# A change to a kernel

A Trainium2 kernel in raw Bass. Each change is traced through the code before it is run; then its result is given, and at the end why.

## The inputs

From the reference program:

~~~python
D_MODEL = 1024
BATCH = 1
SEQ = 256
DEPTH = 2
M_HEADS = 4
M_HEAD_DIM = 128
M_WIDTH = M_HEADS * M_HEAD_DIM
M_CHUNK = 128
CONV_WIDTH = 4
A_HEADS = 8
A_HEAD_DIM = 64
A_WIDTH = A_HEADS * A_HEAD_DIM
MOBA_BLOCK = 256
MOBA_TOPK = 3
Q_CHUNK = 16
REL_BUCKETS = 32
REL_MAX_DIST = 1024
D_FF_DENSE = 2816
N_EXPERTS = 8
TOP_K = 2
D_FF_EXPERT = 3584
N_DENSE = (DEPTH + 1) // 2
N_MOE = DEPTH // 2
EPS = 1e-6
IN_SIZES = (M_WIDTH, M_WIDTH, M_WIDTH, M_WIDTH, M_HEADS, M_HEADS, A_WIDTH, A_WIDTH, A_WIDTH, D_MODEL, D_MODEL)
IN_WIDTH = sum(IN_SIZES)
kernel_name = 'hybrid_mlstm_moba_moe_block'
_drawn_inputs = setup_inputs
def setup_inputs(seed: int = 0) -> dict:
    key = jax.random.key(seed)
    ks = jax.random.split(key, 24)
    f32 = jnp.float32
    def w(k, shape, fan_in):
        return jax.random.normal(k, shape, f32) * (fan_in ** -0.5)
    def gain(k, shape):
        return 1.0 + 0.05 * jax.random.normal(k, shape, f32)
    return {
        'x': jax.random.normal(ks[0], (BATCH, SEQ, D_MODEL), f32),
        'rel_bias': 0.1 * jax.random.normal(ks[1], (REL_BUCKETS, A_HEADS), f32),
        'mix_norm_g': gain(ks[2], (DEPTH, D_MODEL)),
        'w_in': w(ks[3], (DEPTH, D_MODEL, IN_WIDTH), D_MODEL),
        'conv_w': w(ks[4], (DEPTH, CONV_WIDTH, 2 * M_WIDTH), CONV_WIDTH),
        'conv_b': 0.02 * jax.random.normal(ks[5], (DEPTH, 2 * M_WIDTH), f32),
        'igate_b': 0.1 * jax.random.normal(ks[6], (DEPTH, M_HEADS), f32),
        'fgate_b': 3.0 + 3.0 * jax.random.uniform(ks[7], (DEPTH, M_HEADS), f32),
        'mlstm_norm_g': gain(ks[8], (DEPTH, M_WIDTH)),
        'q_norm_g': gain(ks[9], (DEPTH, A_HEAD_DIM)),
        'k_norm_g': gain(ks[10], (DEPTH, A_HEAD_DIM)),
        'w_branch_a': w(ks[11], (DEPTH, M_WIDTH, D_MODEL), M_WIDTH),
        'w_branch_b': w(ks[12], (DEPTH, A_WIDTH, D_MODEL), A_WIDTH),
        'w_out': w(ks[13], (DEPTH, D_MODEL, D_MODEL), D_MODEL),
        'ffn_norm_g': gain(ks[14], (DEPTH, D_MODEL)),
        'dense_w_gate': w(ks[15], (N_DENSE, D_MODEL, D_FF_DENSE), D_MODEL),
        'dense_w_up': w(ks[16], (N_DENSE, D_MODEL, D_FF_DENSE), D_MODEL),
        'dense_w_down': w(ks[17], (N_DENSE, D_FF_DENSE, D_MODEL), D_FF_DENSE),
        'router_w': w(ks[18], (N_MOE, D_MODEL, N_EXPERTS), D_MODEL),
        'expert_w_gate': w(ks[19], (N_MOE, N_EXPERTS, D_MODEL, D_FF_EXPERT), D_MODEL),
        'expert_w_up': w(ks[20], (N_MOE, N_EXPERTS, D_MODEL, D_FF_EXPERT), D_MODEL),
        'expert_w_down': w(ks[21], (N_MOE, N_EXPERTS, D_FF_EXPERT, D_MODEL), D_FF_EXPERT),
    }
def setup_inputs(seed=0):
    import zlib
    import numpy as np
    out = dict(_drawn_inputs(seed))
    spreads = {}
    factors = {'igate_b': 64.0, 'q_norm_g': 4.535, 'k_norm_g': 3.655}
    for name, (base, spread) in spreads.items():
        noise = np.random.default_rng([zlib.crc32(name.encode()), seed]).standard_normal(out[name].shape)
        drawn = base * np.exp(spread * noise) if base else spread * noise
        out[name] = jnp.asarray(drawn.astype(out[name].dtype))
    for name, factor in factors.items():
        out[name] = (out[name] * factor).astype(out[name].dtype)
    return out
~~~

## The kernel

This version passes the check below. Parts that the changes do not touch are left out, as marked.

~~~python
from contextlib import ExitStack
import concourse.bass as bass
from concourse import mybir
F32 = mybir.dt.float32
F32R = mybir.dt.float32r
I32 = mybir.dt.int32
ALU = mybir.AluOpType
ACT = mybir.ActivationFunctionType
AX = mybir.AxisListType.X
P = 128
D = 1024
KT = D // P
S = 256
A = S // P
NL = 2
MH, MD = 4, 128
AH, AD = 8, 64
# ... lines 18 to 20 left out
NE, FE = 8, 3584
EPS = 1e-6
NEG = -1e30
UNIT, PIECE = 2048, 1024
RAW = 6
RING = 14
# ... lines 27 to 29 left out
COLS = 512
MIX = 60
FFD = FD // COLS * 12 + 6
FFE = FE // COLS * 12
FOUR_PARTS = 12
M0 = [0, MIX + FFD]
DN0 = MIX
EX0 = 2 * MIX + FFD
SHORT = EX0 - FOUR_PARTS
UNITS = FFE // 2
assert SHORT % PARTS == 0 and FOUR_PARTS % EXPERT_PARTS == 0 and FFE % EXPERT_PARTS == 0 and UNITS % RING == 0 and FD % COLS == 256
ROUNDS = 2
THIRD, UNUSED = ROUNDS * NE, ROUNDS * NE + 1
# ... lines 43 to 53 stand in the diff
Q0, K0, V0, O0, G0 = 0, MW, 2 * MW, 3 * MW, 4 * MW
AQ0 = G0 + 2 * MH
GA0 = AQ0 + 3 * AW
CHUNK_COLS = [Q0, K0, V0, O0, AQ0, AQ0 + AW, AQ0 + 2 * AW] + [GA0 + COLS * i for i in range(4)]
NCH = len(CHUNK_COLS)
IDENT, TRIU, STRICT, LAST, CAUSAL, IOTA, ONES, IOTA_NARROW = range(8)
R_MIXG, R_FFNG, R_CONVW, R_CONVB, R_MNG, R_QG, R_KG = 0, 16, 32, 96, 112, 120, 122
NVEC = 124
BT = 384
def ffn_order(widths):
    order, at = [], 0
    n = len(widths)
    for c in range(n + 1):
        for kind, cc in (("gate", c), ("up", c), ("down", c - 1)):
# ... lines 68 to 72 left out
def expert_chunks(n):
# ... lines 74 to 78 left out
    order, at = [], 0
    for kind, c in kinds:
        pieces = KT if kind in ("gates", "ups") else 4
        order.append((kind, c, at, pieces))
        at += pieces
# ... lines 84 to 97 stand in the diff
    out = [(kind, "four", k) for k in range(KT) for kind in ("gate", "up")]
    out += [(kind, "two", i) for i in range(KT // 2) for kind in ("gate", "up")]
    out += [unit for c in FOUR for unit in down(c)]
    out += [(kind, "single", i) for i in range(KT // 4) for kind in ("gate", "up")]
    return out + [unit for c in TWO + (SINGLE,) for unit in down(c)]
def is_narrow(j):
    return j == 0 or j % 2 == 1
def wide_before(j):
    return j // 2 - 1
def narrow_before(j):
    return (j + 1) // 2
DENSE_W = [COLS] * (FD // COLS) + [FD % COLS]
EXPERT_W = [COLS] * (FE // COLS)
def program(nc, x_in, rel_bias, mix_norm_g, w_in, conv_w, conv_b, igate_b, fgate_b, mlstm_norm_g,
            q_norm_g, k_norm_g, w_branch_a, w_branch_b, w_out, ffn_norm_g, dense_gate, dense_up, dense_down,
            router_w, expert_gate, expert_up, expert_down, consts, bucket_hot, bucket_mask, bias_rows, out):
    with ExitStack() as ctx:
        def sb(name, shape, dt=F32):
            return ctx.enter_context(nc.sbuf_tensor(name, shape, dt))
        def sem(name):
            return ctx.enter_context(nc.semaphore(name))
# ... lines 119 to 124 stand in the diff
        split_of.close()
        once_parts = sb("once_parts", [P, EXPERT_PARTS, UNIT])
# ... lines 127 to 133 stand in the diff
        pair_count = sb("pair_count", [P, 1], I32)
        experts = sb("experts", [P, JOBS], I32)
# ... lines 136 to 155 left out
        def mb(name, shape, dt=F32):
            return mix.enter_context(nc.sbuf_tensor(name, shape, dt))
# ... lines 158 to 162 left out
        ga = mb("ga", [P, A, D])
# ... lines 164 to 167 left out
        def fb(name, shape, dt=F32):
            return ffn.enter_context(nc.sbuf_tensor(name, shape, dt))
# ... lines 170 to 173 left out
        ffn.close()
        halves_of.close()
# ... lines 176 to 187 stand in the diff
        ex_lo = eb("ex_lo", [P, 2, 4, P], F32R)
        once_acts = once_of.enter_context(nc.sbuf_tensor("once_acts", [P, UNIT], F32))
        once_of.close()
        ex_act = eb("ex_act", [P, 2, COLS])
        y_lo = once_of.enter_context(nc.sbuf_tensor("y_lo", [P, COLS], F32R))
        once_of.close()
        act_narrow = eb("act_narrow", [P, 2, 4, P])
# ... lines 195 to 201 stand in the diff
        pair_pick = eb("pair_pick", [P, A, P + NARROW])
        eb("over_conv_in", [P, 200])
        plan = eb("plan", [P, 576])
        x_narrow = eb("x_narrow", [P, KT, NARROW])
        moe.close()
        keys, gates = [table[:, :, i, :] for i in range(2)]
        gated = rbc[:].rearrange("p (a t) -> p a t", a=A)
        wide_lo = jT_lo[:].rearrange("p k t -> p (k t)")
# ... lines 210 to 235 left out
        pA = ctx.enter_context(nc.psum_tensor("pA", [P, 4, 512], F32))
        pB = ctx.enter_context(nc.psum_tensor("pB", [P, 4, 512], F32))
# ... lines 238 to 251 left out
        B0, B1, B2, B3 = [pA[:, i, :] for i in range(4)]
        B4, B5, B6, B7 = [pB[:, i, :] for i in range(4)]
        def sum_bank(a, half):
            return (B0, B4, B6, B7)[2 * half + a]
        e_loaded = [sem(f"e_loaded{r}") for r in range(RING)]
        RAW_RING = tuple(range(1, RAW + 1))
        w_loaded = [e_loaded[RAW_RING[(u - EX0 // 2) % RAW]] for u in range(RAW)]
        loaded_before = [0] * RING
# ... lines 260 to 265 stand in the diff
                 "vec_zero", "vec_psum", "vec_ready", "brow_psum", "brow_ready", "pads_ready",
# ... lines 267 to 271 left out
                 "haT_psum", "haT_hi_done", "haT_lo_done", "qkn_sq", "qkn_ss", "qkn_rms", "qkn_ready", "qaT_psum",
# ... lines 273 to 314 stand in the diff
            return unit_slot(u, first)[:, PIECE * h:PIECE * (h + 1)]
# ... lines 316 to 319 left out
        def halves_slot(m):
# ... lines 321 to 323 left out
            n = m % PARTS if m < SHORT else (m - SHORT) % EXPERT_PARTS
# ... lines 325 to 341 stand in the diff
                eng.wait_ge(once_loaded[g], (32 if in_halves(u, True) else 16) * (use + 1))
            else:
                n = ring_of_first[u]
                eng.wait_ge(e_loaded[n % RING], loaded_before[n % RING] + 16 * (n // RING + 1))
# ... lines 346 to 350 left out
        assert sum(n for kind, c, at, n in expert_order) == FFE and len(EXPERT_W) % 2 == 1
# ... lines 352 to 361 left out
        def chunk_turns(order):
# ... lines 363 to 367 left out
            last = max(c for kind, c in at_of if kind == "down")
# ... lines 369 to 388 left out
        def n_bank(c):
            return (B0, B1, B4, B5, B6, B7, B3)[c]
        def n_gate(c):
            return slice(NARROW * (c % 2), NARROW * (c % 2) + NARROW)
        def n_up(c):
            return slice(NARROW - NARROW * (c % 2), P - NARROW * (c % 2))
        def n_turn_bank(p):
            return (B0, B1)[p % 2]
        def spaced(bank):
# ... lines 398 to 413 stand in the diff
            for a in range(A):
                sp.dma_start(x[:, a, :], x_in[0, P * a:P * (a + 1), :]).then_inc(s[f"in_x{a}"], 16)
            rows = [(R_FFNG, ffn_norm_g.rearrange("l (k p) -> (l k) p", p=P)),
# ... lines 417 to 419 left out
            def other_constants():
                sp.dma_start(cst[:, 1:8, :], blocks[:, 1:8, :]).then_inc(s["in_rows"], 16)
# ... lines 422 to 465 left out
            def first_free(kind, k):
                if kind == "toep":
                    sp.wait_ge(s["obT_lo_done"], 2 * NL)
# ... lines 469 to 477 stand in the diff
                    sp.wait_ge(s["n_used"], units[0] + 1)
                elif name == "low":
# ... lines 480 to 515 stand in the diff
                def wide_source(kind, c, q):
                    if kind == "down":
                        return down[:, c:c + 1, PIECE * q:PIECE * (q + 2)], 1
                    w = gate if kind in ("gate", "gates") else up
# ... lines 520 to 536 stand in the diff
                            dst = unit_half(u, h, True)
                            part_of = src[:, :, PIECE * h:PIECE * (h + 1)] if k == 1 else src[:, k // 2 * h:k // 2 * (h + 1), :]
                            sp.dma_start(dst.rearrange("p (k n) -> p k n", k=max(k // 2, 1)), part_of)\
                                .then_inc(once_loaded[once[u][0]], 16)
                        continue
                    dst = unit_slot(u, j == 0).rearrange("p (k n) -> p k n", k=k)
                    if j == 0 and u in once:
# ... lines 544 to 550 stand in the diff
                expert(sp.value_load(experts[0:1, j:j + 1], min_val=0, max_val=NE - 1), j)
            for layer in range(NL):
# ... lines 553 to 561 left out
                for half in range(2):
                    k_major(w_branch_a[layer], u + half, COLS * half, COLS)
# ... lines 564 to 570 stand in the diff
                        load(u + 4 + 2 * i + half, wv[:, 4 * i:4 * i + 4, COLS * half:COLS * (half + 1)], 4)
# ... lines 572 to 574 left out
            rounds = load_pair_count(sp)
# ... lines 576 to 580 left out
            for a in range(A):
                for half in range(2):
                    sp.wait_ge(s["summed" if half else "last_added"], a + 1)
                    cols = slice(512 * half, 512 * (half + 1))
# ... lines 585 to 587 left out
        def _(g):
# ... lines 589 to 613 left out
        PAIR = P + NARROW
# ... lines 615 to 629 left out
        def _(pe):
# ... lines 631 to 981 left out
            NCX = len(EXPERT_W)
# ... lines 983 to 1009 left out
            def turn_gated(bank, rows):
# ... lines 1011 to 1027 stand in the diff
                    if part:
                        pe.wait_ge(s["y_lo_done"], 2 * n + 2)
                    for half in range(2):
                        rows = slice(NARROW * half, NARROW * (half + 1))
                        ins = mm(banks[half], spread[rows, kind, a, :], (y_lo if part else y_hi)[rows, 0:512],
                                 start=part == 0 and (start or half == 0), stop=True, skip_group_check=True)
                        if part:
                            ins.then_inc(s["scatter_psum"], 1)
            def job(j, w):
                pe.wait_ge(s["n_x_ready"], w + 4)
                pe.wait_ge(s["spread_ready"], j + 1)
                for kind, c, at, n in expert_order:
# ... lines 1040 to 1054 left out
                    for q in range(n):
# ... lines 1056 to 1076 left out
                        if at + q in (14, 22):
                            a = (14, 22).index(at + q)
                            pe.wait_ge(s["spread_ready"], j + 1)
                            if a:
                                pe.wait_ge(s["added"], 4 * j - 2)
                            scatter_narrow(j - 1, a, (B6, B7))
                        if at + q == 71:
# ... lines 1084 to 1108 stand in the diff
                    for kind in ("gate", "up"):
# ... lines 1110 to 1130 stand in the diff
                        ins = turn(n_turn_bank(p)[:, P * q:P * (q + 1)], ex_act[:, p % 2, P * q:P * (q + 1)], q == 0)
# ... lines 1132 to 1143 stand in the diff
                                         halves_[h][:, COLS * o:COLS * (o + 1)], start=(c == 0 and n == 0 and h == 0),
                                         stop=True, skip_group_check=True)
# ... lines 1146 to 1186 stand in the diff
                    for k in range(KT // 4):
                        gates_ups("single", k)
                if ahead:
                    pe.wait_ge(s["n_turned"], TURNS * i + 3)
                    pe.wait_ge(s["spread_ready"], j + 1)
# ... lines 1192 to 1211 left out
            narrow_job(0, 0, None, "narrow")
            narrow_job(1, 1, "narrow", "wide")
# ... lines 1214 to 1222 stand in the diff
            chain = [0]
            def link(ins):
# ... lines 1225 to 1227 left out
            nxt = [0]
            cap = [EX0]
# ... lines 1230 to 1236 stand in the diff
                    f(halves_slot(m)[0], raw_slot(m),
                      ACT.Copy).then_inc(s["w_hi_done"], 1)
                    nxt[0] += 1
            def after(m, w=0, j=0):
                split_to(m + 1 + (EXPERT_AHEAD if m >= EX0 else AHEAD), w, j)
                eng.wait_ge(s["w_used"], piece_count(m, w))
# ... lines 1243 to 1251 left out
            def rms_half(q, half):
                for a in range(A):
                    eng.wait_ge(s["x_ready"], 4 * (q - 1) + 2 * half + a + 1)
                    cols = slice(512 * half, 512 * (half + 1))
# ... lines 1256 to 1478 left out
            def job(j, w):
                cap[0] = EX0 + FFE
                for t in range(FFE):
                    for c in range(NCX):
                        if t == ee["gate", c]:
                            after(EX0 + t, w, j)
                            eng.wait_ge(s["aT_psum"], T0 + NCX * w + max(c - 1, 0))
                            f(grouped(ex_act[:, c % 2]), spaced(w_banks("gate", c)), ACT.Silu).then_inc(s["silu_done"], 1)
                        if t == te[c]:
                            after(EX0 + t, w, j)
                            eng.wait_ge(s["aT_psum"], T0 + NCX * w + c + 1)
# ... lines 1490 to 1492 left out
                output_rows(j)
# ... lines 1494 to 1502 stand in the diff
                      ACT.Silu).then_inc(s["n_silu_done"], 1)
                if ahead == "wide":
                    gathered(j + 1)
# ... lines 1506 to 1512 stand in the diff
                eng.wait_ge(s["spread_ready"], j + 1)
                f(y_hi[:, 0:512], B2, ACT.Copy, scale=slot_gate[:, kind:kind + 1]).then_inc(s["y_hi_done"], 2)
                if not ahead:
                    for a in range(A):
                        eng.wait_ge(s["scatter_psum"], 4 * j + 2 * a + 2)
                        f(x[:, a, 512:], sum_bank(a, 1), ACT.Copy).then_inc(s["summed"], 1)
            narrow_job(0, 0, None, "narrow")
            narrow_job(1, 1, "narrow", "wide", 0)
            rounds = load_pair_count(eng)
            with eng.Fori(0, rounds) as i:
# ... lines 1523 to 1529 stand in the diff
            chain = [0]
# ... lines 1531 to 1912 left out
                nc.vector.tensor_copy(experts[:], found).then_inc(s["plan_ready"], 1)
# ... lines 1914 to 1974 left out
            def add_half(n, a, half, bank):
                eng.wait_ge(s["scatter_psum"], 4 * n + 2 * a + half + 1)
                y = x[:, a, 512 * half:512 * (half + 1)]
                tt(y, bank, y, ALU.add).then_inc(s["added"], 1)
# ... lines 1979 to 2007 left out
            def gathered_first(banks):
                for half in range(2):
                    eng.wait_ge(s["gather_psum"], half + 1)
                    k0 = KT // 2 * half
# ... lines 2012 to 2015 left out
            def narrow_job(i, j, behind, ahead, w=0):
                def turned(p):
                    eng.wait_ge(s["n_turn_psum"], TURNS * i + p + 1)
                    nc.vector.tensor_copy(act_narrow[:, p % 2], bank_as(n_turn_bank(p), 4, P)).then_inc(s["n_turned"], 1)
                def product(c):
                    rows = n_up(c)
                    eng.wait_ge(s["n_silu_done"], NCX * i + c + 1)
                    acts = grouped(ex_act[rows, c // 2 % 2])
                    tt(acts, spaced(n_bank(c)[rows, :]), acts, ALU.mult).then_inc(s["n_act_done"], 1)
# ... lines 2025 to 2028 left out
                    fill_table()
# ... lines 2030 to 2053 stand in the diff
                if ahead == "wide":
                    cap[0] = EX0 + AHEAD
                    split_to(EX0 + AHEAD, w)
                output_lo(j, y_lo[:], B2, "narrow" if behind else "first", 2)
                if not ahead:
                    for a in range(A):
                        eng.wait_ge(s["scatter_psum"], 4 * j + 2 * a + 1)
# ... lines 2061 to 2067 left out
            rounds = load_pair_count(eng)
            with eng.Fori(0, rounds) as i:
# ... lines 2070 to 2076 stand in the diff
    c = np.zeros((P, 8, P), np.float32)
    c[:, IDENT] = r[:, None] == r
# ... lines 2079 to 2098 left out
def kernel(**inputs):
# ... lines 2100 to 2105 left out
    args = [nc.dram_tensor(n, a.shape, mybir.dt.from_np(a.dtype), kind="ExternalInput").ap()
            for n, a in arrays.items()]
    args.append(nc.dram_tensor("bias_rows_dram", (AH, BT), F32, kind="Internal").ap())
    args.append(nc.dram_tensor("out_dram", (1, S, D), F32, kind="ExternalOutput").ap())
    program(nc, *args)
    return run(nc, [arrays], core_ids=[0]).results[0]["out_dram"]
~~~

## The check

Each version is built for the chip and then run in the instruction-level simulator with its race detector on. The run must end, and the outputs must be finite and agree with the reference within bounds. A version can fail by a data race, a semaphore race, a deadlock, NaN or inf, wrong values, a read of memory that it has not written, or a refusal by the build. The simulator fills memory that was never written with NaN and refuses most reads of bytes that still belong to an earlier tile.

## Change 1, to the kernel above

~~~diff
--- before.py
+++ after.py
@@ -43,11 +43,12 @@
 JOBS = ROUNDS * NE + 2
 CHOOSE = 4
 PLACES = 23
-ONCE_UNITS = [("low", 0, 0, 2), ("jT", 0, 1, 2), ("ex", 0, 2, 1), ("acts", 0, 3, 1), ("halves", 0, 5, 2), ("parts", 0, 17, 2),
-              ("parts", 2, 18, 2), ("parts", 1, 19, 2), ("parts", 3, 20, 1)]
+ONCE_UNITS = [("low", 0, 0, 2), ("ex", 0, 1, 2), ("halves", 0, 3, 2), ("acts", 0, 14, 1), ("parts", 0, 15, 2),
+              ("parts", 2, 16, 2), ("parts", 1, 17, 1), ("parts", 3, 18, 1), ("ga", 0, 21, 1)]
 NOT_AGAIN = [u for name, k, u, uses in ONCE_UNITS if uses == 1]
 ONCE = [(name, k, [u0, PLACES + u0 - sum(u < u0 for u in NOT_AGAIN)][:uses]) for name, k, u0, uses in ONCE_UNITS]
-FIRST_ISSUE = [14, 15, 3, 4, 5, 6, 12, 13, 7, 8, 9, 10, 11, 17, 18, 19, 20, 16, 21, *range(22, UNITS)]
+EARLY = (1, 22)
+FIRST_ISSUE = [12, 13, 14, 2, 3, 4, 10, 11, 5, 6, 7, 8, 9, 15, 16, 17, 18, 19, 20, 21, *range(23, UNITS)]
 NARROW = P // 2
 PAIRS, MORE_PAIRS = 2, 5
 WIDE_JOBS = 3
@@ -84,14 +85,20 @@
     return order
 FOUR, TWO, SINGLE = (0, 1, 2, 3), (4, 5), 6
 TURNS = 4
-def narrow_units():
-    out = [(kind, "four", k) for k in range(KT) for kind in ("gate", "up")]
-    out += [(kind, "three", (h, part)) for h in range(2) for kind in ("gate", "up") for part in range(3)]
-    return out + [("down", c, i) for c in range(FE // COLS) for i in range(2)]
-THREE_K = ((0, 1), (1, 3), (3, 4))
-def narrow_issue():
-    three = [16 + 6 * h + part + 3 * up for h in range(2) for part in range(3) for up in range(2)]
-    return [*range(16), *three, *range(28, UNITS)]
+RUN = RING // 2
+ROW, ROWS = FE, 2 * KT
+RUN_ROWS = RUN * UNIT // ROW
+NARROW_STEPS = ROWS + 2 * (FE // COLS)
+def narrow_items():
+    rows = [(("up" if r % 2 else "gate", r // 2), r // RUN_ROWS // 2, r // RUN_ROWS % 2, r % RUN_ROWS,
+             r % RUN_ROWS * ROW, ROW) for r in range(ROWS)]
+    downs, slots = [], [0, 0]
+    for part in ((0, 2), (2, 2), (4, 2), (6, 1), (7, 1), (8, 2), (10, 2), (12, 1), (13, 1)):
+        first, halves = part
+        run = first // RUN
+        downs.append((("down", first, halves), 2, run, slots[run], first % RUN * UNIT, halves * UNIT))
+        slots[run] += 1
+    return rows + downs
 def first_units():
     def down(c):
         return [("down", c, i) for i in range(2)]
@@ -119,6 +126,10 @@
         sb("to_line", [P, 96])
         low_slots = sb("low_slots", [P, UNIT])
         low_half = sb("low_half", [P, PIECE])
+        run_of = ExitStack()
+        first_run = run_of.enter_context(nc.sbuf_tensor("first_run", [P, RUN * UNIT], F32))
+        run_of.close()
+        toep = sb("toep", [P, AH, S])
         raw = sb("raw", [P, RAW, UNIT])
         split_of = ExitStack()
         w_hi, w_lo = [split_of.enter_context(nc.sbuf_tensor(n, [P, EXPERT_PARTS, PIECE], F32R)) for n in ("w_hi", "w_lo")]
@@ -127,7 +138,6 @@
         x = sb("x", [P, A, D])
         cst = sb("cst", [P, 8, P])
         vec = sb("vec", [P, P])
-        toep = sb("toep", [P, AH, S])
         gbias = sb("gbias", [P, NL, 2 * MH])
         small = sb("small", [P, 256])
         rt = sb("rt", [P, 32])
@@ -176,12 +186,8 @@
         moe = ExitStack()
         def eb(name, shape, dt=F32):
             return moe.enter_context(nc.sbuf_tensor(name, shape, dt))
-        late = eb("late", [P, 6, UNIT])
+        late = eb("late", [P, RUN, UNIT])
         once_of = ExitStack()
-        once_jT = once_of.enter_context(nc.sbuf_tensor("once_jT", [P, UNIT], F32))
-        once_of.close()
-        jT_hi = eb("jT_hi", [P, KT, P], F32R)
-        jT_lo = eb("jT_lo", [P, KT, P], F32R)
         once_ex = once_of.enter_context(nc.sbuf_tensor("once_ex", [P, UNIT], F32))
         once_of.close()
         ex_hi = eb("ex_hi", [P, 2, 4, P], F32R)
@@ -195,7 +201,10 @@
         once_y = once_of.enter_context(nc.sbuf_tensor("once_y", [P, D], F32))
         once_of.close()
         y_hi = eb("y_hi", [P, D], F32R)
-        over_ga = eb("over_ga", [P, UNIT])
+        once_ga = once_of.enter_context(nc.sbuf_tensor("once_ga", [P, UNIT], F32))
+        once_of.close()
+        jT_hi = eb("jT_hi", [P, KT, P], F32R)
+        jT_lo = eb("jT_lo", [P, KT, P], F32R)
         eb("to_gb", [P, 8])
         xn = eb("xn", [P, A, D])
         spread = eb("spread", [P, 2, A, P], F32R)
@@ -260,6 +269,7 @@
         for u in range(EX0 // 2):
             loaded_before[RAW_RING[(u - EX0 // 2) % RAW]] += 16
         once_loaded = [sem(f"once_loaded{g}") for g in range(len(ONCE))]
+        row_loaded = [[sem(f"row_loaded{run}_{slot}") for slot in range(RUN_ROWS + run)] for run in range(2)]
         names = ["w_hi_done", "w_lo_done", "w_used",
                  "in_x0", "in_x1", "first_landed", "in_first", "in_rows", "in_bias", "in_narrow", "stored", "tables_stored",
                  "toep_loaded", "act_chain", "dve_chain",
@@ -273,42 +283,43 @@
                  "qaT_ready", "lg_psum", "L_ready", "P_ready", "PT_psum", "PT_ready", "o_psum", "Pn_ready",
                  "obT_hi_done", "obT_lo_done", "y_ready", "yT_psum",
                  "silu_done", "act_done", "aT_psum", "aT_hi_done", "aT_lo_done", "h_parts",
-                 "n_x_ready", "n_used", "n_silu_done", "n_act_done", "n_turn_psum", "n_turned",
+                 "n_x_ready", "n_used", "n_ups", "n_silu_done", "n_act_done", "n_turn_psum", "n_turned",
                  "logit_psum", "route_exp", "route_sel", "sel_ready", "rank_psum", "pick_ready", "spread_psum", "spread_ready",
                  "gather_psum", "xg_hi_done", "xg_lo_done",
                  "scatter_psum", "block0_done", "added", "yT_hi", "rstd_ready", "xb_psum", "xb_act", "xb_dve", "router_ready", "choose_chain", "plan_ready", "narrow_psum", "narrow_rows",
                  "y_hi_done", "y_lo_done", "last_added", "summed"]
         s = {n: sem(n) for n in names}
         block = ctx.enter_context(nc.Block())
-        RING_SLOTS = ([("toep", 0)] + [("raw", k) for k in range(RAW)] + [("late", k) for k in range(6)] +
-                      [("over_ga", 0)])
+        RING_SLOTS = [("toep", 0)] + [("raw", k) for k in range(RAW)] + [("late", k) for k in range(RUN)]
         assert len(RING_SLOTS) == RING and all(RING_SLOTS[n] == ("raw", k) for k, n in enumerate(RAW_RING))
         once = {u: (g, use) for g, (name, k, units) in enumerate(ONCE) for use, u in enumerate(units)}
         ring_of_first = {u: n for n, u in enumerate(u for u in range(UNITS) if u not in once)}
         first_of_ring = {n: u for u, n in ring_of_first.items()}
+        FIRST_LAPS = len(ring_of_first) // RING
+        assert FIRST_LAPS * RING == len(ring_of_first)
+        items = narrow_items()
+        item_at = {unit[:2]: place[:3] for unit, *place in items}
         def ring_slot(kind, k):
             if kind == "toep":
                 return toep[:].rearrange("p h j -> p (h j)")
             if kind == "raw":
                 return raw[:, k, :]
-            return late[:, k, :] if kind == "late" else over_ga[:]
-        def three_run(kind, h):
-            run = (raw, late)[h][:, 0:3, :] if kind == "gate" else (raw, late)[h][:, 3:6, :]
-            return run.rearrange("p s n -> p (s n)").rearrange("p (k n) -> p k n", k=4)
+            return late[:, k, :]
+        def run_part(run, at, size):
+            return (first_run[:] if run == 0 else late[:].rearrange("p s n -> p (s n)"))[:, at:at + size]
         def once_slot(u):
             name, k = ONCE[once[u][0]][:2]
             if name == "low":
                 return low_slots[:]
             if name == "parts":
                 return once_parts[:, k, :]
-            return {"ex": once_ex, "jT": once_jT, "acts": once_acts}[name][:]
+            return {"ex": once_ex, "ga": once_ga, "acts": once_acts}[name][:]
         def in_halves(u, first):
             return first and u in once and ONCE[once[u][0]][0] == "halves"
         def unit_slot(u, first):
             if first and u in once:
                 return once_slot(u)
-            n = ring_of_first[u] if first else u - len(once)
-            return ring_slot(*RING_SLOTS[n % RING])
+            return ring_slot(*RING_SLOTS[(ring_of_first[u] if first else u) % RING])
         def unit_half(u, h, first):
             if in_halves(u, first):
                 return (low_half, once_y)[h][:]
@@ -325,17 +336,19 @@
             if n < EXPERT_PARTS:
                 return w_hi[:, n, :], w_lo[:, n, :]
             return early_hi[:, n - EXPERT_PARTS, :], early_lo[:, n - EXPERT_PARTS, :]
-        def wait_loaded(eng, m, j):
+        def wait_loaded(eng, m, w):
             if m == 0:
                 eng.wait_ge(s["first_landed"], 16)
             elif m < EX0:
                 eng.wait_ge(w_loaded[m // 2 % RAW], 16 * (m // 2 // RAW + 1))
             else:
-                wait_unit(eng, (m - EX0) // 2, j)
-        def wait_unit(eng, u, j):
-            n = u - len(once)
-            eng.wait_ge(e_loaded[n % RING],
-                        loaded_before[n % RING] + 16 * (n // RING + 1) + 16 * (UNITS // RING) * j)
+                wait_unit(eng, (m - EX0) // 2, w)
+        def wait_unit(eng, u, w):
+            eng.wait_ge(e_loaded[u % RING],
+                        loaded_before[u % RING] + 16 * (FIRST_LAPS + u // RING + 1) + 16 * (UNITS // RING) * w)
+        def wait_item(eng, kind, c, w):
+            at_pass, run, slot = item_at[kind, c]
+            eng.wait_ge(row_loaded[run][slot], 16 * (at_pass + 1) + 48 * w)
         def wait_first_unit(eng, u):
             if u in once:
                 g, use = once[u]
@@ -398,16 +411,8 @@
             return bank.rearrange("p (j q) -> p q j", q=4)
         def grouped(t):
             return t.rearrange("p (q j) -> p q j", q=4)
-        orders = first_units(), narrow_units()
-        assert all(len(order) == UNITS for order in orders)
-        first_at, narrow_at = [{unit: u for u, unit in enumerate(order)} for order in orders]
-        assert all((narrow_at[kind, "three", (h, 0)] - len(once)) % RING == 1 + 6 * h + 3 * (kind == "up")
-                   for kind in ("gate", "up") for h in range(2))
-        def released(j, u):
-            kind, c, i = orders[j > 0][u]
-            if c != "three":
-                return u + 1
-            return narrow_at["gate", "three", (i[0], 0)] + 2 * i[1] + 2
+        first_at = {unit: u for u, unit in enumerate(first_units())}
+        assert len(first_at) == UNITS
         @block.sync
         def _(sp):
             blocks = consts.rearrange("p (b c) -> p b c", b=8)
@@ -469,9 +474,10 @@
                 elif kind == "raw":
                     sp.wait_ge(s["w_lo_done"], EX0 - 2 * RAW + 2 * k + 2)
                 elif kind == "late":
-                    sp.wait_ge(s["w_used"], (SHORT, M0[1] + 4 * NCH, EX0)[k // 2])
-                else:
-                    sp.wait_ge(s["logit_psum"], 1)
+                    if k == 6:
+                        sp.wait_ge(s["haT_lo_done"], 2 * NL)
+                    else:
+                        sp.wait_ge(s["w_used"], (SHORT, M0[1] + 4 * NCH, EX0)[k // 2])
             def once_free(g, use):
                 name, k, units = ONCE[g]
                 if use:
@@ -480,36 +486,45 @@
                     return
                 elif name in ("halves", "acts"):
                     sp.wait_ge(s["obT_lo_done"], 2 * NL)
-                elif name in ("jT", "ex"):
+                elif name == "ex":
                     sp.wait_ge(s["haT_lo_done"], 2 * NL)
                 elif name == "parts":
                     sp.wait_ge(s["w_used"], EX0 - EXPERT_PARTS + 2 * (k % 2) + 2)
+                elif name == "ga":
+                    sp.wait_ge(s["logit_psum"], 1)
+            def part_free(j, at_pass, run, at, size):
+                owner, before = (j, at_pass - 1) if at_pass else (j - 1, (FIRST_LAPS if j == 1 else 3) - 1)
+                places = range(at // UNIT, -(-(at + size) // UNIT))
+                if owner == 0:
+                    sp.wait_ge(s["n_used"], max(first_of_ring[RING * before + RUN * run + q] for q in places) + 1)
+                elif not is_narrow(owner):
+                    sp.wait_ge(s["w_lo_done"], EX0 + FFE * wide_before(owner) + 2 * (RING * before + RUN * run + places[-1]) + 2)
                 else:
-                    sp.wait_ge(s["w_used"], EX0)
+                    if before == 2:
+                        last = ROWS + RUN * run + places[-1]
+                    else:
+                        last = RUN_ROWS * (2 * before + run) + (at + size - 1) // ROW
+                    sp.wait_ge(s["n_used"], UNITS + NARROW_STEPS * (narrow_before(owner) - 1) + last + 1)
             def slot_free(j, u):
-                n = (ring_of_first[u] if j == 0 else UNITS * j + u - len(once)) - RING
-                if n < 0:
-                    first_free(*RING_SLOTS[n + RING])
-                    return
-                owner, at = (0, first_of_ring[n]) if n in first_of_ring else divmod(n + len(once), UNITS)
-                if is_narrow(owner):
-                    sp.wait_ge(s["n_used"], UNITS * narrow_before(owner) + released(owner, at))
+                n = ring_of_first[u] if j == 0 else u
+                if j == 0 and n < RING:
+                    first_free(*RING_SLOTS[n])
+                elif j == 0:
+                    sp.wait_ge(s["n_used"], first_of_ring[n - RING] + 1)
                 else:
-                    sp.wait_ge(s["w_lo_done"], EX0 + FFE * wide_before(owner) + 2 * at + 2)
+                    part_free(j, n // RING, n % RING // RUN, n % RUN * UNIT, UNIT)
+            first_order = first_units()
             wide_units = [(kind, c, q) for kind, c, at, n in expert_order for q in range(0, n, 2)]
             def expert(e, j, part=None):
                 gate, up, down = [w[0][bass.ds(e, 1)] for w in (expert_gate, expert_up, expert_down)]
                 gate, up = [w.rearrange("e (k p) n -> p (e k) n", p=P) for w in (gate, up)]
                 down = down.rearrange("e (c p r) n -> p (e c) (r n)", p=P, r=4)
-                def narrow_source(kind, c, i):
+                def first_source(kind, c, i):
                     if kind == "down":
                         return down[:, c:c + 1, UNIT * i:UNIT * (i + 1)], 1
                     w = gate if kind == "gate" else up
                     if c == "four":
                         return w[:, i:i + 1, 0:UNIT], 1
-                    if c == "three":
-                        k0, k1 = [KT // 2 * i[0] + k for k in THREE_K[i[1]]]
-                        return w[:, k0:k1, COLS * TWO[0]:], k1 - k0
                     if c == "two":
                         return w[:, 2 * i:2 * i + 2, COLS * TWO[0]:COLS * SINGLE], 2
                     return w[:, 4 * i:4 * i + 4, COLS * SINGLE:], 4
@@ -520,17 +535,18 @@
                     if kind in ("gates", "ups"):
                         return w[:, q:q + 2, COLS * (2 * c + 1):COLS * (2 * c + 3)], 2
                     return w[:, 2 * q:2 * q + 4, COLS * c:COLS * (c + 1)], 4
-                for u in part or (narrow_issue() if is_narrow(j) else range(UNITS)):
-                    unit = orders[j > 0][u]
-                    src, k = narrow_source(*unit) if is_narrow(j) else wide_source(*wide_units[u])
-                    if is_narrow(j) and unit[1] == "three":
-                        n = u - len(once)
-                        slot_free(j, u)
-                        if unit[2][1] == 1:
-                            slot_free(j, u + 1)
-                        k0, k1 = THREE_K[unit[2][1]]
-                        sp.dma_start(three_run(unit[0], unit[2][0])[:, k0:k1, :], src).then_inc(e_loaded[n % RING], 16)
-                        continue
+                if j and is_narrow(j):
+                    for (kind, c, *n), at_pass, run, slot, at, size in items:
+                        part_free(j, at_pass, run, at, size)
+                        if kind == "down":
+                            src = down[:, c // 2:c // 2 + 1, UNIT * (c % 2):UNIT * (c % 2 + n[0])]
+                        else:
+                            src = (gate if kind == "gate" else up)[:, c:c + 1, :]
+                        sp.dma_start(run_part(run, at, size).rearrange("p (k n) -> p k n", k=1), src)\
+                            .then_inc(row_loaded[run][slot], 16)
+                    return
+                for u in part or range(UNITS):
+                    src, k = wide_source(*wide_units[u]) if j else first_source(*first_order[u])
                     if in_halves(u, j == 0):
                         once_free(*once[u])
                         for h in range(2):
@@ -544,7 +560,7 @@
                         once_free(*once[u])
                         sp.dma_start(dst, src).then_inc(once_loaded[once[u][0]], 16)
                     else:
-                        n = ring_of_first[u] if j == 0 else u - len(once)
+                        n = ring_of_first[u] if j == 0 else u
                         slot_free(j, u)
                         sp.dma_start(dst, src).then_inc(e_loaded[n % RING], 16)
             def chosen_expert(j):
@@ -564,7 +580,7 @@
                 for half in range(2):
                     k_major(w_branch_b[layer], u + 2 + half, COLS * half, COLS)
                 if layer:
-                    expert(0, 0, (1, 2))
+                    expert(0, 0, EARLY)
                 wv = w_out[layer].rearrange("(k p) n -> p k n", p=P)
                 for i in range(2):
                     for half in range(2):
@@ -1011,17 +1027,17 @@
                 for a in range(A):
                     ins = turn(bank[:, P * a:P * (a + 1)], rows[:, a, :], a == 0)
                 ins.then_inc(s["spread_psum"], 1)
-            def scatter_wide(n, a):
+            def scatter_half(n, a, half, wide):
                 pe.wait_ge(s["y_hi_done"], 2 * n + 2)
                 pe.wait_ge(s["y_lo_done"], 2 * n + 2)
                 pe.wait_ge(s["spread_ready"], n + 1)
-                if a:
-                    pe.wait_ge(s["added"], 4 * n + 2)
-                for half in range(2):
-                    cols = slice(512 * half, 512 * (half + 1))
-                    mm((B3, B6)[half], spread[:, 0, a, :], y_hi[:, cols], start=True, stop=True, skip_group_check=True)
-                    mm((B3, B6)[half], spread[:, 0, a, :], wide_lo[:, cols], start=False, stop=True,
-                       skip_group_check=True).then_inc(s["scatter_psum"], 1)
+                if a or half:
+                    pe.wait_ge(s["added"], 4 * n + 2 * a + half)
+                cols = slice(512 * half, 512 * (half + 1)) if wide else slice(0, 512)
+                rows = slice(0, P) if wide else slice(NARROW * half, NARROW * (half + 1))
+                mm(B2, spread[rows, 0, a, :], y_hi[rows, cols], start=True, stop=True, skip_group_check=True)
+                mm(B2, spread[rows, 0, a, :], (wide_lo if wide else y_lo)[rows, cols], start=False, stop=True,
+                   skip_group_check=True).then_inc(s["scatter_psum"], 1)
             def scatter_narrow(n, a, banks, kind=1, start=True):
                 pe.wait_ge(s["y_hi_done"], 2 * n + 2)
                 for part in range(2):
@@ -1084,25 +1100,23 @@
                             pe.wait_ge(s["spread_ready"], j + 1)
                             pe.wait_ge(s["added"], 4 * j)
                             turn_gated(B1, next_gated)
-            def narrow_job(i, j, behind, ahead):
+            def narrow_job(i, j, behind, ahead, w=0):
                 def unit(kind, c, n):
-                    u = (narrow_at if behind else first_at)[kind, c, n]
-                    if behind:
-                        wait_unit(pe, u, j)
-                    else:
-                        wait_first_unit(pe, u)
-                    return [unit_half(u, h, not behind) for h in range(2)]
-                def gate_or_up(kind, c, k, unit_halves, at):
+                    u = first_at[kind, c, n]
+                    wait_first_unit(pe, u)
+                    return [unit_half(u, h, True) for h in range(2)]
+                def gate_or_up(kind, c, k, weights):
                     rows = n_gate(c) if kind == "gate" else n_up(c)
-                    return mm(n_bank(c)[rows, :], x_narrow[:, k, :],
-                              unit_halves[at // 2][:, COLS * (at % 2):COLS * (at % 2 + 1)], start=(k == 0), stop=True,
+                    return mm(n_bank(c)[rows, :], x_narrow[:, k, :], weights, start=(k == 0), stop=True,
                               skip_group_check=True)
+                def column(halves_, at):
+                    return halves_[at // 2][:, COLS * (at % 2):COLS * (at % 2 + 1)]
                 def gates_ups(name, i):
                     if name == "single":
                         gate, up = unit("gate", name, i), unit("up", name, i)
                         for n in range(4):
-                            gate_or_up("gate", SINGLE, 4 * i + n, gate, n)
-                            ins = gate_or_up("up", SINGLE, 4 * i + n, up, n)
+                            gate_or_up("gate", SINGLE, 4 * i + n, column(gate, n))
+                            ins = gate_or_up("up", SINGLE, 4 * i + n, column(up, n))
                         ins.then_inc(s["n_used"], 2)
                         return
                     chunks_, per = (FOUR, 1) if name == "four" else (TWO, 2)
@@ -1110,21 +1124,22 @@
                         halves_ = unit(kind, name, i)
                         for n in range(per):
                             for m, c in enumerate(chunks_):
-                                ins = gate_or_up(kind, c, per * i + n, halves_, len(chunks_) * n + m)
+                                ins = gate_or_up(kind, c, per * i + n, column(halves_, len(chunks_) * n + m))
                         ins.then_inc(s["n_used"], 1)
-                def gates_ups_three(k):
-                    h, kk = divmod(k, KT // 2)
-                    part = (kk + 1) // 2
-                    runs = {}
-                    for kind in ("gate", "up"):
-                        wait_unit(pe, narrow_at[kind, "three", (h, part)], j)
-                        runs[kind] = three_run(kind, h)[:, kk, :]
-                    for kind, c in (("gate", 4), ("gate", 5), ("up", 4), ("up", 5), ("gate", 6), ("up", 6)):
-                        at = COLS * (c - TWO[0])
-                        ins = mm(n_bank(c)[n_gate(c) if kind == "gate" else n_up(c), :], x_narrow[:, k, :],
-                                 runs[kind][:, at:at + COLS], start=(k == 0), stop=True, skip_group_check=True)
-                    if kk:
-                        ins.then_inc(s["n_used"], 2)
+                def row(kind, k):
+                    at_pass, run, slot = item_at[kind, k]
+                    wait_item(pe, kind, k, w)
+                    weights = run_part(run, slot * ROW, ROW)
+                    for c in range(NCX):
+                        if (kind, k, c) == ("gate", 0, SINGLE) and behind == "wide":
+                            pe.wait_ge(s["y_hi_done"], 2 * j)
+                            pe.wait_ge(s["y_lo_done"], 2 * j)
+                        if (kind, k, c) == ("up", KT - 1, SINGLE):
+                            turn_acts(0)
+                        ins = gate_or_up(kind, c, k, weights[:, COLS * c:COLS * (c + 1)])
+                        if (kind, k) == ("up", KT - 1) and c != SINGLE:
+                            ins.then_inc(s["n_ups"], 1)
+                    ins.then_inc(s["n_used"], 1)
                 def turn_acts(p):
                     pe.wait_ge(s["n_act_done"], NCX * i + min(2 * p + 2, NCX))
                     for q in range(4):
@@ -1132,12 +1147,16 @@
                     ins.then_inc(s["n_turn_psum"], 1)
                 def down(c):
                     pe.wait_ge(s["n_turned"], TURNS * i + c // 2 + 1)
-                    if c == 0 and behind:
-                        pe.wait_ge(s["y_hi_done"], 2 * j)
-                        pe.wait_ge(s["y_lo_done"], 2 * j)
                     acts = act_narrow[:, c // 2 % 2, :, n_up(c)]
                     for n in range(2):
-                        halves_ = unit("down", c, n)
+                        if behind:
+                            u = 2 * c + n
+                            if ("down", u) in item_at:
+                                wait_item(pe, "down", u, w)
+                            weights = run_part(u // RUN, u % RUN * UNIT, UNIT)
+                            halves_ = [weights[:, PIECE * h:PIECE * (h + 1)] for h in range(2)]
+                        else:
+                            halves_ = unit("down", c, n)
                         for h in range(2):
                             for o in range(2):
                                 ins = mm(B2[NARROW * o:NARROW * (o + 1), :], acts[:, 2 * n + h, :],
@@ -1146,41 +1165,32 @@
                         ins.then_inc(s["n_used"], 1)
                 if behind:
                     pe.wait_ge(s["n_x_ready"], i + 2)
-                if behind == "wide":
-                    pe.wait_ge(s["spread_ready"], j)
-                for k in range(KT):
-                    if not behind:
+                    pe.wait_ge(s["spread_ready"], j if behind == "wide" else j + 1)
+                    for k in range(KT):
+                        for kind in ("gate", "up"):
+                            row(kind, k)
+                        if 1 <= k <= 4:
+                            scatter_half(j - 1, (k - 1) // 2, (k - 1) % 2, behind == "wide")
+                    pe.wait_ge(s["added"], 4 * j)
+                    down(0)
+                    turn_acts(1)
+                    down(1)
+                    turn_acts(2)
+                else:
+                    for k in range(KT):
                         pe.wait_ge(s["n_x_ready"], k // (KT // 2) + 1)
-                    gates_ups("four", k)
-                    if k == 1 and not behind:
-                        pe.wait_ge(s["plan_ready"], 1)
-                        turn_gated(B7, gated)
-                    if k in (2, 5) and behind:
-                        a = (2, 5).index(k)
-                        if behind == "wide":
-                            scatter_wide(j - 1, a)
-                        else:
-                            pe.wait_ge(s["spread_ready"], j)
-                            if a:
-                                pe.wait_ge(s["added"], 4 * j - 2)
-                            scatter_narrow(j - 1, a, (B3, B6), kind=0)
-                if behind:
-                    pe.wait_ge(s["added"], 4 * j)
-                if behind != "wide":
+                        gates_ups("four", k)
+                        if k == 1:
+                            pe.wait_ge(s["plan_ready"], 1)
+                            turn_gated(B7, gated)
                     pe.wait_ge(s["spread_ready"], j + 1)
-                if behind:
-                    for k in range(KT):
-                        gates_ups_three(k)
-                        if k in (2, 4):
-                            turn_acts(k // 2 - 1)
-                else:
                     for k in range(KT // 2):
                         gates_ups("two", k)
                         if k in (1, 2):
                             turn_acts(k - 1)
-                down(0)
-                down(1)
-                turn_acts(2)
+                    down(0)
+                    down(1)
+                    turn_acts(2)
                 down(2)
                 down(3)
                 if not behind:
@@ -1214,9 +1224,9 @@
             rounds = load_pair_count(pe)
             with pe.Fori(0, rounds) as i:
                 job(2 * i + 2, i)
-                narrow_job(i + 2, 2 * i + 3, "wide", "wide")
+                narrow_job(i + 2, 2 * i + 3, "wide", "wide", i + 1)
             job(2 * rounds + 2, rounds)
-            narrow_job(rounds + 2, 2 * rounds + 3, "wide", None)
+            narrow_job(rounds + 2, 2 * rounds + 3, "wide", None, rounds + 1)
         @block.scalar
         def _(eng):
             f = nc.scalar.activation
@@ -1230,7 +1240,7 @@
             def split_to(m_end, w=0, j=0):
                 while nxt[0] < min(m_end, cap[0]):
                     m = nxt[0]
-                    wait_loaded(eng, m, j)
+                    wait_loaded(eng, m, w)
                     parts = EXPERT_PARTS if m >= SHORT + EXPERT_PARTS else PARTS
                     if m >= PARTS:
                         eng.wait_ge(s["w_used"], piece_count(m - parts, w))
@@ -1494,9 +1504,12 @@
             def narrow_job(i, j, behind, ahead, w=0):
                 for c in range(NCX):
                     last = ("up", "four", KT - 1) if c in FOUR else ("up", "two", 3) if c in TWO else ("up", "single", 1)
-                    if behind and c not in FOUR:
-                        last = ("up", "three", (1, 2))
-                    eng.wait_ge(s["n_used"], UNITS * i + (narrow_at if behind else first_at)[last] + 1)
+                    if not behind:
+                        eng.wait_ge(s["n_used"], first_at[last] + 1)
+                    elif c != SINGLE:
+                        eng.wait_ge(s["n_ups"], (NCX - 1) * w + c + 1)
+                    else:
+                        eng.wait_ge(s["n_used"], UNITS + NARROW_STEPS * w + ROWS)
                     if c >= 4:
                         eng.wait_ge(s["n_turn_psum"], TURNS * i + c // 2 - 1)
                     f(grouped(ex_act[n_up(c), c // 2 % 2]), spaced(n_bank(c)[n_gate(c), :]),
@@ -1506,7 +1519,7 @@
                 if ahead == "wide":
                     cap[0] = EX0 + AHEAD
                     split_to(EX0 + AHEAD, w, j + 1)
-                eng.wait_ge(s["n_used"], UNITS * (i + 1))
+                eng.wait_ge(s["n_used"], UNITS + NARROW_STEPS * w + NARROW_STEPS if behind else UNITS)
                 if behind:
                     eng.wait_ge(s["scatter_psum"], 4 * j)
                 kind = 1 if behind else 0
@@ -1523,7 +1536,7 @@
                 job(2 * i + 2, i)
                 narrow_job(i + 2, 2 * i + 3, "wide", "wide", i + 1)
             job(2 * rounds + 2, rounds)
-            narrow_job(rounds + 2, 2 * rounds + 3, "wide", None)
+            narrow_job(rounds + 2, 2 * rounds + 3, "wide", None, rounds + 1)
         @block.vector
         def _(eng):
             tt, ts, stt = nc.vector.tensor_tensor, nc.vector.tensor_scalar, nc.vector.scalar_tensor_tensor
@@ -2030,24 +2043,35 @@
                 else:
                     for a in range(A):
                         for half in range(2):
-                            add_half(j - 1, a, half, (B3, B6)[half])
+                            add_half(j - 1, a, half, B2)
                 if ahead:
                     choose(j + 1, ahead)
                 if ahead == "wide":
                     choose(j + 2, "second")
-                for c in FOUR:
-                    product(c)
-                for p in range(2):
-                    turned(p)
-                for c in TWO:
-                    product(c)
-                turned(2)
-                product(SINGLE)
+                if behind:
+                    for c in FOUR[:3]:
+                        product(c)
+                    turned(0)
+                    product(FOUR[3])
+                    for c in TWO:
+                        product(c)
+                    turned(1)
+                    product(SINGLE)
+                    turned(2)
+                else:
+                    for c in FOUR:
+                        product(c)
+                    for p in range(2):
+                        turned(p)
+                    for c in TWO:
+                        product(c)
+                    turned(2)
+                    product(SINGLE)
                 if ahead == "wide":
                     gathered(w, j + 2)
                     spread_out(j + 1, 0, B0)
                 if ahead == "narrow":
-                    eng.wait_ge(s["n_used"], UNITS * i + first_at["up", "single", 1] + 1)
+                    eng.wait_ge(s["n_used"], first_at["up", "single", 1] + 1)
                     gathered_narrow(j + 1, B6)
                     spread_out(j + 1, 1, B7)
                 turned(3)
@@ -2070,7 +2094,7 @@
                 job(2 * i + 2, i)
                 narrow_job(i + 2, 2 * i + 3, "wide", "wide", i + 1)
             job(2 * rounds + 2, rounds)
-            narrow_job(rounds + 2, 2 * rounds + 3, "wide", None)
+            narrow_job(rounds + 2, 2 * rounds + 3, "wide", None, rounds + 1)
 def tables():
     import numpy as np
     r = np.arange(P)
~~~

### Trace

1. The diff, in order.
 - Constants: ONCE_UNITS, EARLY and FIRST_ISSUE renumbered; `jT` dropped, `ga` added, PLACES still 23.
 - `narrow_units`/`narrow_issue` replaced by `narrow_items`: 16 whole rows of 3584, then 9 down items.
 - SBUF: `first_run` [P, 7*2048] laid over `toep` plus `raw`; `toep` moved; `late` grows to 7 units; `once_jT` and `over_ga` go; `once_ga` lies under `jT_hi`/`jT_lo`.
 - Semaphores: `row_loaded` (4 and 5), `n_ups`.
 - SP: `part_free`, `slot_free`, `first_free`, `once_free`, row loads.
 - PE: `scatter_half` into B2; `row`, `down`, new order of turns.
 - ACT and DVE: new thresholds and new order of products.

2. Sizes. RUN = 7, RUN_ROWS = 7*2048//3584 = 14336//3584 = 4 exactly. `first_run` holds 14336 floats: `toep` is 8*256 = 2048, `raw` is 6*2048 = 12288, sum 14336. `first_run` closes before `toep` and `raw` are allocated, so both sit on the same bytes. `late` becomes 7*2048. Ring slots: toep, raw 0-5, late 0-6, 14 in all; the assert `RING_SLOTS[n] == ("raw", k)` for n = 1..6 holds. SBUF growth: `late` +8 KiB, `once_jT`'s jT pair moved rather than added, and it takes `over_ga`'s 8 KiB place (jT_hi and jT_lo are 4 KiB each); the old jT place of 8 KiB vanishes. Net growth is 8 - 8 = 0, so no space question remains.

3. Counts of first units. ONCE: low 2, ex 2, halves 2, acts 1, parts 2,2,1,1, ga 1. NOT_AGAIN = [14,17,18,21]. Second uses: low 23; ex 1 -> 24; halves 3 -> 26; parts 15 -> 23+15-1 = 37; parts 16 -> 38. Units in `once`: 9+5 = 14. UNITS = FFE//2 = 84//2 = 42. ring_of_first has 28 entries, FIRST_LAPS = 2, and the assert passes. FIRST_ISSUE with the early units 0, 1, 22: the list has 20 entries before 23 (12,13,14,2,3,4,10,11,5..9,15..21), covering 2..21, and then 23..41. Units 1 and 22 are EARLY; unit 0 lies in left-out lines (formerly 0 with 1, 2 early and 16 in the list), so unit 0 issued elsewhere is consistent with the old scheme: old list covered 3..41, leaving 0, 1, 2. Here 0 remains likewise.

4. Early units. Unit 1 is ("ex",0), waits `haT_lo_done`, 2*NL. Unit 22: ring index is the number of non-once units below 22: 22 minus {0,1,3,14,15,16,17,18,21} = 13, slot 13 = late 6. `first_free` waits `haT_lo_done` for k == 6. Could late 6 lie under something alive later than that? late's 7 units span 56 KiB from the start of moe; the old jT began at 48 KiB with the guard `haT_lo_done` for `jT`, `ex`. The new late 6 has exactly the old jT's bytes, and `ex` keeps its place (48+8 KiB). Both guards are unchanged for the same bytes. The same goes for ga: the old over_ga guard was `logit_psum`, kept.

5. Does `jT_hi`/`jT_lo` at the old over_ga place need a wait against once_ga reads? Unit 21 is a first-job weight consumed by PE in job 0. jT is written for the wide job at j = 2 by split of the gathered x; before that job 1's rows pass. The old jT bytes were once_jT, used by units 1 and 24 similarly. `ga` has one use. Job 1 is PE-ordered after job 0 and the wide gather follows job 1's `n_used`-dependent work, so nothing overlaps.

6. `raw` moved beside `toep`; its split pieces keep the same per-slot waits. Row load in job 1: at_pass 0, run 0, owner 0, `before` = FIRST_LAPS-1 = 1. places for row slot 0: at 0, size 3584 -> range(0, 2). It waits `n_used` of max(first_of_ring[14], [15]) + 1. All earlier ring units in those places are first_of_ring[0], [1], used earlier in order. That covers reads by PE. Are in-order `n_used` counts monotone with unit number in job 0? "four" units rise by 1 in order of first_units; the "two" pairs too; singles add 2 after both; downs 0,1,2,3 follow, then the rest. Unit order is preserved.

7. Passes in a row job. Rows 0-3 run 0 pass 0, 4-7 run 1 pass 0, 8-11 run 0 pass 1, 12-15 run 1 pass 1. Downs: pass 2. For at_pass 1, owner j, before 0: row r waits n_used >= UNITS + 30*(narrow_before(j)-1) + 4*(0+run) + last row + 1. narrow_before(1) = 1, so base is 42; NARROW_STEPS = 16+14 = 30. Row 8 slot 0 waits 42 + 0 + 1: row 0 consumed. For a down (0,2): at 0, size 4096, last byte 4095//3584 = 1; waits 4*2+1+1 = 10: rows 8, 9 done. Correct. Item (6,1): at 12288, size 2048, end 14335//3584 = 3. Good.

8. Row semaphores. Run 0 has slots 0..3, run 1 slots 0..4. Downs: run 0: (0,2),(2,2),(4,2),(6,1) are 4; run 1: (7,1),(8,2),(10,2),(12,1),(13,1) are 5. RUN_ROWS + run gives 4 and 5. Slot 4 of run 1 is incremented once per job, by the down at 13 only. `wait_item` waits `16 * (at_pass + 1) + 48 * w` = 48 + 48*w for that item. After job 1 (w = 0) the semaphore is 16; is 48 ever reached? It depends on an initial offset: `row_loaded` is created fresh by `sem(...)` with nothing printed that adds to it. In job 1, item (13,1) is `("down", 13, 1)`, key ("down", 13) in `item_at`: `unit[:2]`, place[:3] = (2, 1, 4). PE `down(6)` n = 1: u = 13 and `wait_item(pe, "down", 13, 0)` waits row_loaded[1][4] >= 16*3 = 48.

9. Question: does any other DMA increment slot 4 of run 1? Rows use slot r % 4, at most 3. The SP loop does `.then_inc(row_loaded[run][slot], 16)` once per item. Slots within run 1: start 0 for (7,1), 1 for (8,2), 2 for (10,2), 3 for (12,1), 4 for (13,1). So slot 4 gets 16 per narrow job, against a wait for 48. The semaphore could only be raised by later jobs' loads, and job 3's load into this place waits for progress past job 1 and the wide job between, which PE never reaches. A line in the gaps pre-incrementing it (for example an increment of 32) would change this; the printed hunks show that all uses introduced here are new names, so unchanged left-out lines cannot name `row_loaded`.

10. Check that `down(6)` really runs with n = 1: `halves` for n in range(2), u = 2*c+n = 12, 13; both are keys. The tail after down(3) is partly left out, yet product depth needs chunk SINGLE = 6, and the NARROW_STEPS count of 30 needs both of its `n_used` increments. u = 13 therefore must be consumed, and PE waits there.

11. Remaining places. 

   `n_ups`: 6 increments per narrow job, wait (NCX-1)*w + c + 1 = 6w+c+1, consistent. `turn_acts(0)` sits before chunk 6 of the last up row and needs n_act_done of chunks 0, 1, which need n_ups 1, 2: already issued before it. DVE products 0-2, then turned(0), then 3, 4, 5, turned(1): ACT c = 4 waits n_turn_psum TURNS*i+1, met by turn_acts(0). Consistent.

   `scatter_half` into B2: each later half waits `added`, and down(0) writes B2 only after `added` 4*j. Each scatter opens with start=True and DVE adds B2 each time. Ordered.

12. Weighing. The slot 4 wait needs 48 in a semaphore that receives 16 in job 1. PE stops at down 13, then ACT's `n_used` wait for y_hi and everything behind stops. This is met on every schedule, in the first row job. The other traced places close on `part_free`, `n_ups` and `added`. The forecast is a run that never ends.

Verdict before the run: it deadlocks (chance of passing: 4 in 100).

### Result

The version deadlocked.

~~~text
DeadlockException: Deadlock detected!
simulate(): machine quiescent with 21 timeline(s) still parked — deadlock:
  Core 0: SP waits for PE, PE waits for SP.
  The program has branches, so an instruction said to be still to come may never run.
  Core 0: SP is stuck at I-14244 (FusedRegOps, just before kernel.py:565): n_used (Sem220) is 71 and must be >= 72. PE I-6975 (Matmult, kernel.py:1162) would add 1, but comes 3 instructions after I-6972, where PE is stuck; 60 more instructions would add to it.
  Core 0: PE is stuck at I-6972 (Matmult, kernel.py:1162): row_loaded1_4 (Sem131) is 16 and must be >= 48. SP I-782 (DMACopy, kernel.py:545) would add 16, but comes 93 instructions after I-14244, where SP is stuck; 7 more instructions would add to it.
  Core 0: DVE is stuck at I-13055 (EventSemaphore, just before kernel.py:1965): y_hi_done (Sem250) is 2 and must be >= 4. ACT I-10512 (Activation, kernel.py:1527) would add 2, but comes 2 instructions after I-10510, where ACT is stuck; 6 more instructions would add to it.
  Core 0: ACT is stuck at I-10510 (EventSemaphore, just before kernel.py:1527): n_used (Sem220) is 71 and must be >= 72. PE I-6975 (Matmult, kernel.p
~~~

## Trying a fix

Steps 8 and 9 found this: `row_loaded1_4` is 16 against PE's wait for 48. SP's `n_used` 71 of 72 follows from it, as do the ACT and DVE lines. Slots past `RUN_ROWS` need a count of 16 per narrow job in `wait_item`; the other eight keep 48.

~~~diff
--- before.py
+++ after.py
@@ -349,5 +349,6 @@
         def wait_item(eng, kind, c, w):
             at_pass, run, slot = item_at[kind, c]
-            eng.wait_ge(row_loaded[run][slot], 16 * (at_pass + 1) + 48 * w)
+            count = at_pass + 1 + 3 * w if slot < RUN_ROWS else w + 1
+            eng.wait_ge(row_loaded[run][slot], 16 * count)
         def wait_first_unit(eng, u):
             if u in once:
~~~

Slot 4 of run 1 now waits for 16 * (w + 1), exactly what item (13, 1) has added by that job; slots 0 to 3 still gain 48 per job. The patch adds no memory or semaphore. Later jobs have not run yet: B6, B7 and B3 are written from the first row, and a race with left-out readers of the wide job could show. The printed waits cover the places traced, so a pass is more likely. Chance of passing: 82 in 100.

The patched version passed the check.

The pass confirms that the count for slot 4 of run 1 was the only fault the check found in change 1; the patched version was not run on a chip. The patch cures the fault: PE still waits for the load of down item 13, once per row job, and no overlap or part of the change is given up. The banks B6, B7 and B3, for which the forecast feared a race, and the later row jobs raised no complaint.

## Why change 1 failed

The rule: a wait's threshold must be a count that its own semaphore reaches only after the load it needs has landed, and reaches without an increment that itself depends on the wait. The 48 per job in `wait_item` comes from two rows and one down item, but `slots[run] += 1` gives run 1 a fifth down item, and no row uses that slot.

Before the change, the loads of the narrow jobs after job 0 used the ring's semaphores, and the assert's `UNITS % RING == 0` gave each the same count per job.

By the code, a chip would hang too (not run): the wait cannot be met. The Trainium skill, in "Debugging Trainium Hangs", names unsatisfiable semaphore waits as a cause.

The trace in hindsight. Steps 8 and 9 decided it, and they hold.

Step 6 is false in "singles add 2 after both; downs 0,1,2,3 follow". `first_units` puts those downs at units 24 to 31, before the singles at 32 to 35. Its conclusion about unit order survives.

Step 7 is false in "waits 4*2+1+1 = 10". With the base `UNITS` of 42 it is 52. Its "last byte 4095" is the last fp32 element, since `at` and `size` count elements; the quotient stands.

Step 10 rested on the partly omitted tail of `narrow_job`, and step 5's claim about the gather was a guess. The first result settles that down item 13 is reached and that nothing else had raised its semaphore. The patched version's pass bears out that no race is found at the moved `jT_hi` and `jT_lo`.

To carry over. When loads of unequal passes share a table of semaphores and one wait formula, count the increments that each semaphore gets per round and compare them with the formula, above all for a slot that exists in only one run.
